# A change to a kernel

A Trainium2 kernel in raw Bass. Each change is traced through the code before it is run; then its result is given, and at the end why.

## The inputs

From the reference program:

~~~python
D_MODEL = 1024
BATCH = 1
SEQ = 512
DEPTH = 2
N_MIXERS = 2
POOL_WINDOWS = (2, 4, 8, 16)
N_POOL_GROUPS = len(POOL_WINDOWS)
POOL_GROUP_DIM = D_MODEL // N_POOL_GROUPS
HEAD_DIM = 64
N_HEADS = D_MODEL // HEAD_DIM
DIL_CONFIGS = ((128, 1), (512, 4), (2048, 16))
N_DIL_GROUPS = len(DIL_CONFIGS)
ATTN_WIDTH = N_HEADS * HEAD_DIM
QKV_WIDTH = N_DIL_GROUPS * 3 * ATTN_WIDTH
D_FF = 2816
MACARON_WEIGHT = 0.5
ALPHA = (2.0 * DEPTH) ** 0.25
BETA = (8.0 * DEPTH) ** -0.25
LN_EPS = 1e-5
MASK_VALUE = -1e30
RET_HEADS = 4
RET_DK = 64
RET_DV = 128
RET_CHUNK = 128
RET_THETA = 10000.0
DSA_HEADS = 8
DSA_KV_HEADS = 2
DSA_DH = 64
DSA_ROT = DSA_DH // 4
ROPE_THETA = 500000.0
IDX_HEADS = 4
IDX_DH = 64
IDX_ROT = IDX_DH // 4
TOPK_MAX = 256
Q_BLOCK = 128
GLA_HEADS = 4
GLA_DK = 64
GLA_DV = 128
GLA_RANK = 16
GLA_TAU = 16.0
GLA_CHUNK = 64
N_BRANCH = 3
RMS_EPS = 1e-6
RET_W = RET_HEADS * RET_DV
DSA_W = DSA_HEADS * DSA_DH
GLA_W = GLA_HEADS * GLA_DV
_drawn_inputs = setup_inputs
def setup_inputs(seed=0):
    out = dict(first_inputs(seed))
    for name, value in second_inputs(seed + 1).items():
        if name != "x":
            out[name + "_2"] = value
    return out
def setup_inputs(seed=0):
    import zlib
    import numpy as np
    out = dict(_drawn_inputs(seed))
    spreads = {}
    factors = {'pre_norm_2': 5.792,
     'post_norm_2': 8.0,
     'gla_w_lr_2': 8.0,
     'gla_b_lr_2': 49.888,
     'w_br_dsa_2': 4.236}
    for name, (base, spread) in spreads.items():
        noise = np.random.default_rng([zlib.crc32(name.encode()), seed]).standard_normal(out[name].shape)
        drawn = base * np.exp(spread * noise) if base else spread * noise
        out[name] = jnp.asarray(drawn.astype(out[name].dtype))
    for name, factor in factors.items():
        out[name] = (out[name] * factor).astype(out[name].dtype)
    return out
~~~

## The kernel

This version passes the check below. Parts that the changes do not touch are left out, as marked.

~~~python
from contextlib import ExitStack, contextmanager
import numpy as np
import concourse.bass as bass
from concourse import mybir
from concourse.alu_op_type import AluOpType as ALU
ACT = mybir.ActivationFunctionType
AX = mybir.AxisListType
F32 = mybir.dt.float32
F32R = mybir.dt.float32r
I32 = mybir.dt.int32
U8 = mybir.dt.uint8
P = 128
# ... lines 13 to 15 left out
KT = D // P
# ... lines 17 to 27 left out
E = 64
# ... lines 29 to 64 left out
        half = rot // 2
        freq = np.zeros(64, f32)
        base = (theta ** (-np.arange(half) * 2.0 / rot)).astype(f32)
        freq[:half] = base
        freq[half:rot] = base
        swap = np.zeros((64, 64), f32)
        for i in range(half):
            swap[i, i + half] = -1.0
            swap[i + half, i] = 1.0
        c["freq_" + name] = np.tile(freq, 2).reshape(P, 1)
        c["swap_" + name] = np.kron(np.eye(2, dtype=f32), swap).T.copy()
    log_g = np.log1p(-np.exp2(-5.0 - np.arange(4, dtype=f32))).astype(f32)
    rel = (np.arange(T)[None, :] - p[:, None]).astype(f32)
    decay = [np.where(rel >= 0, np.exp(lg * np.maximum(rel, 0)), 0.0) for lg in log_g]
    c["decay"] = np.concatenate(decay, axis=1).astype(f32)
    c["causal"] = np.where(p[None, :] > p[:, None], f32(-BIG), f32(0)).astype(f32)
    masks = []
    for l in range(7):
        b = p >> l
        masks.append((b[None, :] % 2 == 1) & (b[:, None] == b[None, :] - 1))
    masks.append(p[:, None] == p[None, :])
    c["level_masks"] = np.concatenate(masks, axis=1).astype(np.int32)
    return c
CONSTANTS = constants()
class Signal:
    def __init__(self, sem):
        self.sem, self.made, self.rolled = sem, 0, None
    def now(self):
        return self.made if self.rolled is None else self.rolled + self.made
    def up(self, ins):
        ins.then_inc(self.sem, 1)
        self.made += 1
        return self.now()
@contextmanager
def rolled(eng, count, raised):
    with eng.Fori(0, count) as i:
        before = {}
        for s, per in raised.items():
            before[s] = (s.made, s.rolled)
            s.rolled = i * per if s.rolled is None else s.rolled + i * per
        yield i
    for s, per in raised.items():
# ... lines 107 to 112 stand in the diff
TAIL = KT + 2
NORM = dict(zsum_ready=1, mean_ready=1, shifted=KT, tail_mm=2, sq_ready=TAIL, sums_ready=2, off_ready=2, off_squared=2, var_part=2, var_ready=2,
            logs=2, std_ready=2, centred=2 * KT, t_ready=2 * KT, x_ready=KT, xh_ready=2 * KT, acts=2 * KT)
POOL_ORDER = (0, 1, 2, 3)
POOL_TILES = tuple(2 * g + m for g in POOL_ORDER for m in range(2))
POOLED = dict(u_ready=KT, mixed=KT, mixed_hi=KT, mixed_lo=KT, y_full=KT, y_hi=KT, y_lo=KT, z_ready=KT + 2)
QUAD_PAIRS = 2 * 4
ATTN_PAIRS = QUADS * QUAD_PAIRS
ATTN = dict(scored=ATTN_PAIRS, near_done=ATTN_PAIRS, sc_ready=3 * ATTN_PAIRS, nbias=2 * ATTN_PAIRS, probs=2 * ATTN_PAIRS, normed=2 * ATTN_PAIRS,
            t_done=3 * ATTN_PAIRS, pt_copied=3 * ATTN_PAIRS, pv_done=ATTN_PAIRS, lin_ev=18 * QUADS,
            qk_low=4 * QUADS, o_hi=2 * QUADS, o_lo=2 * QUADS, z_ready=KT + 2)
MIXER_ORDER = ("idx_q", "idx_k", "ret_q", "ret_k", "ret_v0", "ret_v1", "ret_g0", "ret_g1",
               "dsa_q0", "dsa_q1", "dsa_kv", "dsa_g0", "dsa_g1", "gla_a", "gla_k", "gla_q", "lr", "mix_ret",
               "gla_v0", "gla_v1", "gla_g0", "gla_g1", "mix_dsa", "mix_gla", "out")
FILL = MIXER_ORDER[2:23]
INDEX_PAIRS = 3 * 2
DSA_PAIRS = 4 * 4
RET_STEPS = 2 * 4
ROPES = 3 + 4 + 5
LEVELS = 9
MIXER = dict(scored=DSA_PAIRS, sc_ready=DSA_PAIRS, nbias=DSA_PAIRS, probs=2 * DSA_PAIRS, normed=2 * DSA_PAIRS,
             t_done=DSA_PAIRS, pt_copied=DSA_PAIRS, pv_done=DSA_PAIRS, dsa_out=4,
             lin_ev=2 * 21 + 4 * KT - 2, rot=ROPES, rope_done=ROPES, idx_mm=INDEX_PAIRS, idx_relu=INDEX_PAIRS,
             idx_acc=2 * INDEX_PAIRS, kd_ready=4, ikd_ready=1, dv_turned=1, dv_ready=1,
             br_full=8, br_hi=12, br_lo=12, mixed=24, g_done=4,
             ret_mm=RET_STEPS, st_ready=RET_STEPS, head_done=8, hsq=8, hvar=8, hstd=8, og_done=4,
             lr_mm=2, la_parts=2, la_ready=2, ex_ready=2 * LEVELS * 2, qk_ready=2 * LEVELS * 2,
             lvl_mm=2 * 2 * 10, lvl_cp=2 * 2 * 8, la_next=2 * (LEVELS - 1), so_cp=8,
             e_sq=2 * KT, e_var=2, e_root=2, e_std=2, e_scaled=2 * KT, xh_ready=3 * KT, acts=3 * KT,
             tail_mm=2, o_ev=4, o_sq=TAIL, o_add=WHOLE - 2, o_sum=1, o_var=2, o_root=2, o_std=2, o_scaled=2 * KT, x_out=2 * KT)
class Stage:
    def __init__(self, kind, index, per, base, chunk0):
        self.kind, self.index, self.per, self.base, self.chunk0 = kind, index, per, base, chunk0
        self.index_in_kind = 0
    def at(self, name, n):
        return self.base.get(name, 0) + n
def add(*parts):
    out = {}
    for part in parts:
        for k, v in part.items():
            out[k] = out.get(k, 0) + v
    return out
PRIMED = dict(acc=4, w_lo=8, gate_act=2, hid=2, hid_lo=2, z_ready=4)
SIGNALS = ("acc w_hi w_lo gate_act hid hid_hi hid_lo z_ready zsum_ready mean_ready shifted tail_mm sums_ready off_ready off_squared var_ready logs centred sq_ready "
           "var_part std_ready t_ready x_ready xh_ready acts dve_step act_step "
# ... lines 158 to 161 left out
           "e_sq e_var e_root e_std e_scaled o_ev o_sq o_add o_sum o_var o_root o_std o_scaled x_out ada_mul ada_mm ada_out mod_ready la_next so_cp dv_turned dv_ready dsa_out g_done og_done").split()
class Kernel:
    def __init__(self, nc, dram, stages, ctx):
# ... lines 165 to 176 left out
        self.ones = sb("ones", [P, P])
        self.eps = sb("eps", [P, 6])
# ... lines 179 to 189 left out
        self.zsum, self.std = self.stats[:, 0], self.stats[:, 1]
        self.ps = ctx.enter_context(nc.psum_tensor("ps", [P, 8, T], F32))
        sem = lambda n: ctx.enter_context(nc.semaphore(n))
# ... lines 193 to 195 left out
        self.landed = [[sem(f"landed_{slot}_{part}") for part in ("first", "second")] for slot in ("even", "odd")]
# ... lines 197 to 238 left out
    def part_source(part, i):
        w, k0, k, (first, per), width = part
        col = first + per * i if per else first
# ... lines 242 to 262 left out
    def pool_weights(self, pool):
        s = self.s
        pool.wait_ge(self.setup, 1)
        def split(c, turn, slot, parts, i):
            n = sum(part[2] * part[4] for part in parts)
            raw, hi, lo = (b[:, slot, 0:n] for b in (self.w_raw, self.wh, self.wl))
            first = parts[0][2] * parts[0][4]
# ... lines 270 to 273 left out
            def high(q):
                if (q + 1) * n // 4 > first >= q * n // 4:
# ... lines 276 to 309 left out
    def x_tile(self, pe, st, later=0):
# ... lines 311 to 328 left out
    def act_start(self, act, st):
# ... lines 330 to 335 left out
        def load(first, last):
            for dst, src in consts[first:last]:
                act.dma_start(dst, src).then_inc(self.consts_in, 16)
        act.wait_ge(self.setup, 7)
        self.act_then(act, self.nc.scalar.activation(self.eps[:, 5:6], self.zero[:], ACT.Silu))
# ... lines 341 to 351 left out
        self.act_then(act, self.nc.scalar.activation(self.c_act[:], self.c_act[:], ACT.Silu))
    def dve_start(self, dve, st):
# ... lines 354 to 357 left out
        nc.vector.memset(self.ones[:], 1.0 / D).then_inc(self.setup, 1)
        for i, v in enumerate((LN_EPS, 4 * LN_EPS, RMS_EPS, np.pi / 2, 4 * RMS_EPS)):
            nc.vector.memset(self.eps[:, i:i + 1], v).then_inc(self.setup, 1)
# ... lines 361 to 364 left out
    def pe_start(self, pe, st):
        pe.sem_inc(self.s["acc"].sem, PRIMED["acc"])
        pe.wait_ge(self.setup, 7)
        self.pe_spin(3, 0, 22)
# ... lines 369 to 386 left out
    def half(ap, h, residue=False):
        if residue:
            return ap.rearrange("q (r p) -> q r p", r=4)[:, :, 64 * h:64 * h + 64]
        return ap[:, HALF * h:HALF * (h + 1)]
    TAIL_BANK, OFF_BANK, VAR_BANK = (6, 2), (4, 6), (5, 7)
# ... lines 392 to 398 left out
    def var(self, h):
        return self.ps[:, self.VAR_BANK[h], 0:HALF]
    def rstd(self, h):
        return self.ps[:, self.VAR_BANK[h], HALF:T]
    def tail_square(self, m, h):
        return self.half(self.sq[:, m % 2], h)
    def pe_shift(self, pe, st):
        s = self.s
        pe.wait_ge(s["zsum_ready"].sem, st.at("zsum_ready", 1))
        s["mean_ready"].up(self.nc.tensor.matmul(self.ps[:, self.shift_bank(st)], self.ones[:], self.zsum[:], start=True, stop=True))
    def pe_half_sums(self, pe, st, h, parts=(0, 1, 2)):
        s = self.s
        for what in range(2):
            out, signal = ((self.off(h), "off_ready"), (self.var(h), "var_part"))[what]
            for n in parts:
                if n == 0:
                    pe.wait_ge(s["sums_ready"].sem, st.at("sums_ready", what + 1))
                    part = self.half((self.zsum, self.std)[what], h)
                else:
                    name = ("z_ready", "sq_ready")[what]
                    pe.wait_ge(s[name].sem, st.at(name, WHOLE + 2 * h + n))
                    part = self.tail_square(n - 1, h) if what else self.half(self.x[:, WHOLE + n - 1], h)
                mm = self.nc.tensor.matmul(out, self.ones[:], part, start=n == 0, stop=n == 2)
            if n == 2:
                s[signal].up(mm)
    LAG = 2
    def pe_spin(self, bank, at, n):
        out = self.ps[:, bank, at:at + P]
        for _ in range(n):
            self.nc.tensor.matmul(out, self.ones[:], self.ones[:], start=True, stop=True)
    def pe_first(self, pe, st, residue=False):
        s, c = self.s, st.chunk0
        before = self.stages[self.stages.index(st) - 1]
        if before.kind == "start":
            self.pe_begin(pe, st)
            return
        for h in range(2):
            for step in range(2 * KT):
                for n in range(2):
                    k = step - (self.LAG, KT)[h] * n
# ... lines 439 to 446 stand in the diff
                    if h == 0 and k % 2 == 0:
                        self.wait_chunk(pe, c + n, k // 2)
                    xh, xl = (self.half(a[:, k], h, residue) for a in (self.xh, self.xl))
                    for m in range(2):
                        out = self.half(self.ps[:, 2 * n + m], h, residue)
                        w = slice(k * 256 + m * P, k * 256 + m * P + P)
                        for q, (a, b) in enumerate(((self.wh, xh), (self.wh, xl), (self.wl, xh))):
                            mm = self.nc.tensor.matmul(out, a[:, (c + n) % 2, w], b, start=k == 0 and q == 0, stop=k == KT - 1 and q == 2)
                        if h == 1 and k == KT - 1:
                            s["acc"].up(mm)
                if h == 0 and step == 2:
                    self.pe_half_sums(pe, before, 1)
    def pe_last(self, pe, st, chunks, xs, residue=False, sums=None):
        s = self.s
        xh, xl = xs
        at = 0
        sums = sums or self.pe_half_sums
        for n, (c, k, ready) in enumerate(chunks):
            last = n == len(chunks) - 1
            self.wait_chunk(pe, c)
            if ready:
                ready()
            for m, h in (((0, 0), (1, 0), (0, 1), (1, 1)) if last else ((0, 0), (0, 1), (1, 0), (1, 1))):
                if n == 0 and (m, h) == (0, 0) and "z_ready" in st.per:
                    pe.wait_ge(s["z_ready"].sem, st.at("z_ready", 4))
                out = self.tail_out(h, m, residue)
                for t in range(k):
                    if last and t == 3 and m != h:
                        sums(pe, st, 0, (2,) if h else (0, 1))
                    w = slice(t * 256 + m * P, t * 256 + m * P + P)
                    for q, (a, b) in enumerate(((self.wh, xh), (self.wh, xl), (self.wl, xh))):
                        mm = self.nc.tensor.matmul(out, a[:, c % 2, w], self.half(b(at + t), h, residue),
                                                   start=n == 0 and t == 0 and q == 0, stop=last and t == k - 1 and q == 2)
                if last and h == 0:
                    s["tail_mm"].up(mm)
                if h == 1:
                    s["acc"].up(mm)
            at += k
    def tail_out(self, h, m, residue=False):
        out = self.ps[:, self.TAIL_BANK[h] + m, 0:HALF]
        return out.rearrange("q (r p) -> q r p", r=4) if residue else out
    def dve_norm_sums(self, dve, st, ev, out_done, residue=False):
# ... lines 489 to 493 left out
        s["zsum_ready"].up(nc.vector.tensor_tensor(self.zsum[:], self.x[:, 0], self.x[:, 1], ALU.add))
# ... lines 495 to 499 left out
        def sums(n, src, m):
            out = (self.zsum, self.std)[n]
            if m > 1:
                dve.wait_ge(s["dve_step"].sem, steps[n])
            ins = nc.vector.tensor_tensor(out, src[:, 0] if m == 1 else out, src[:, m], ALU.add)
# ... lines 505 to 526 left out
        s = self.s
        if h == 0:
            dve.wait_ge(s["tail_mm"].sem, st.at("tail_mm", m + 1))
        else:
            dve.wait_ge(s["acc"].sem, out_done(m))
        x = self.half(self.x[:, WHOLE + m], h)
        if residue:
            x = self.by_residue(x)
        s["z_ready"].up(self.nc.vector.scalar_tensor_tensor(x, x, self.residual(st), self.tail_out(h, m, residue), ALU.mult, ALU.add))
    def splits(self, kind, index):
        return (kind, index) != ("ffn", 2 * DEPTH - 1)
    def act_complete(self, act, st):
        norm = self.stages[self.stages.index(st) - 1]
        if norm.kind == "start":
            return
        u = self.ln_of(norm.kind, norm.index)[0]
        for m in range(KT):
            act.wait_ge(self.s["acts"].sem, st.at("acts", 0))
            self.s["x_ready"].up(self.nc.scalar.activation(self.x[:, m], self.x[:, m], ACT.Identity, bias=self.ln[:, 1, u, m:m + 1]))
    def act_norm(self, act, st):
        nc, s = self.nc, self.s
        u, eps = self.ln_of(st.kind, st.index)
        def square(m, h=None):
            if h is None:
                if m < 2:
                    act.wait_ge(s["shifted"].sem, st.at("shifted", WHOLE + m + 1))
                else:
                    act.wait_ge(s["z_ready"].sem, st.at("z_ready", m + 1))
                out, src = self.squares[:, m], self.x[:, m]
            else:
                act.wait_ge(s["z_ready"].sem, st.at("z_ready", WHOLE + 2 * h + m + 1))
                out, src = self.tail_square(m, h), self.half(self.x[:, WHOLE + m], h)
            s["sq_ready"].up(nc.scalar.activation(out, src, ACT.Square))
        def square_off(h):
            act.wait_ge(s["off_ready"].sem, st.at("off_ready", h + 1))
            s["off_squared"].up(nc.scalar.activation(self.half(self.zsum, h), self.off(h), ACT.Square))
        def rstd(h, step):
            v = self.half(self.zsum, h)
            if step == 0:
                act.wait_ge(s["var_ready"].sem, st.at("var_ready", h + 1))
                s["logs"].up(nc.scalar.activation(v, v, ACT.Ln, bias=self.eps[:, eps:eps + 1]))
# ... lines 568 to 577 stand in the diff
            if self.splits(st.kind, st.index):
                hi, full, _ = self.split_views(st, m, h)
                s["xh_ready"].up(nc.scalar.activation(hi, full, ACT.Identity, bias=bias))
            else:
                x = self.half(self.x[:, m], h)
                s["x_ready"].up(nc.scalar.activation(x, x, ACT.Identity, bias=bias))
        self.act_complete(act, st)
# ... lines 585 to 591 stand in the diff
        def first(turn):
            for m in range(KT):
                tile(m, 0)
                if m == 1:
                    square(0, 1)
                    square(1, 1)
                if m == 4:
# ... lines 599 to 613 stand in the diff
        for m in range(KT):
            self.act_entry_high(act, enter, m, 0)
        for m in range(KT):
            tile(m, 1)
        self.act_entry_root(act, enter, 1)
        for m in range(KT):
            self.act_entry_high(act, enter, m, 1)
    def split_views(self, st, m, h):
        residue = (st.kind, st.index) == self.BEFORE_ATTN
        full = self.half(self.x[:, m], h)
        return self.half(self.xh[:, m], h, residue), self.by_residue(full) if residue else full, self.half(self.xl[:, m], h, residue)
    BEFORE_ATTN = ("ffn", 2)
    def dve_norm(self, dve, st, tail):
        nc, s = self.nc, self.s
        splits = self.splits(st.kind, st.index)
        u = self.ln_of(st.kind, st.index)[0]
        def variance(h):
            dve.wait_ge(s["off_squared"].sem, st.at("off_squared", h + 1))
            dve.wait_ge(s["var_part"].sem, st.at("var_part", h + 1))
            v = self.half(self.zsum, h)
            s["var_ready"].up(nc.vector.tensor_tensor(v, self.var(h), v, ALU.subtract))
        def centre(m, h):
            if m >= WHOLE:
                dve.wait_ge(s["z_ready"].sem, st.at("z_ready", WHOLE + 2 * h + m - WHOLE + 1))
            x = self.half(self.x[:, m], h)
            s["centred"].up(nc.vector.tensor_tensor(x, x, self.off(h), ALU.subtract))
        def scale(m, h):
            if m == 0:
                dve.wait_ge(s["std_ready"].sem, st.at("std_ready", h + 1))
            dve.wait_ge(s["centred"].sem, st.at("centred", KT * h + m + 1))
            x = self.half(self.x[:, m], h)
            s["t_ready"].up(nc.vector.scalar_tensor_tensor(x, x, self.ln[:, 0, u, m:m + 1], self.rstd(h), ALU.mult, ALU.mult))
        def low(m, h):
            if not splits:
                return
# ... lines 649 to 665 stand in the diff
                    tail(0, 1)
                    tail(1, 1)
                if m == 5:
                    variance(1)
                if m > 5:
                    centre(2 * m - 12, 1)
                    centre(2 * m - 11, 1)
            low(KT - 1, 0)
            for m in range(4, KT):
                centre(m, 1)
            for m in range(KT):
                scale(m, 1)
                if m:
                    low(m - 1, 1)
            low(KT - 1, 1)
            return
        enter = self.stages[self.stages.index(st) + 1]
        def square(m, h):
            dve.wait_ge(s["x_ready"].sem, st.at("x_ready", KT + KT * h + m + 1))
            x = self.half(self.x[:, m], h)
            s["e_sq"].up(nc.vector.tensor_tensor(self.half(self.squares[:, m], h), x, x, ALU.mult))
        def tiles(h):
            for m in range(KT + 2):
                if m < KT:
# ... lines 690 to 714 stand in the diff
        return self.ps[:, self.ENTRY_BANK[h], 0:HALF]
    def entry_std(self, h):
        return self.ps[:, self.ENTRY_BANK[h], HALF:T]
    def pe_entry(self, pe, st):
        s, c = self.s, st.chunk0
        before = self.stages[self.stages.index(st) - 1]
        for h in range(2):
            if h == 0 and before.kind == "ffn":
                self.pe_spin(0, 0, 0)
            for m in range(KT):
                pe.wait_ge(s["e_sq"].sem, st.at("e_sq", KT * h + m + 1))
                mm = self.nc.tensor.matmul(self.entry_mean(h), self.ones[:], self.half(self.squares[:, m], h), start=m == 0, stop=m == KT - 1)
            s["e_var"].up(mm)
            if h:
                self.pe_spin(2, 0, 14)
            if h == 0:
                pe.wait_ge(s["lin_ev"].sem, st.at("lin_ev", 0))
                self.pe_spin(0, 0, 14)
            for step in range(2 * KT):
                for n, width in ((0, 256), (1, P)):
                    k = step - (self.LAG, KT)[h] * n
                    if not 0 <= k < KT:
                        continue
                    if n == 0:
                        pe.wait_ge(s["acts"].sem, st.at("acts", KT * h + k + 1))
                    elif k == h == 0 and before.kind == "ffn":
                        pe.wait_ge(s["centred"].sem, before.at("centred", 2 * KT))
                    if h == 0 and k % 2 == 0:
                        self.wait_chunk(pe, c + n, k // 2)
                    xh, xl = (self.half(a[:, k], h) for a in (self.xh, self.xl))
                    for m in range(width // P):
                        out = self.half(self.ps[:, self.IDX_K_BANK if n else m], h)
                        w = slice(k * width + m * P, k * width + m * P + P)
                        for q, (a, b) in enumerate(((self.wh, xh), (self.wh, xl), (self.wl, xh))):
                            mm = self.nc.tensor.matmul(out, a[:, (c + n) % 2, w], b, start=k == 0 and q == 0, stop=k == KT - 1 and q == 2)
                        if h == 1 and k == KT - 1:
                            s["acc"].up(mm)
# ... lines 752 to 767 stand in the diff
            dve.wait_ge(s["xh_ready"].sem, st.at("xh_ready", KT * h + m + 1))
            s["acts"].up(nc.vector.scalar_tensor_tensor(self.half(self.xl[:, m], h), self.half(self.mx_h[:, m], h), self.mod[:, n, m:m + 1],
                                                        self.half(self.xh[:, m], h).bitcast(F32), ALU.add, ALU.subtract))
        dve.wait_ge(s["e_std"].sem, st.at("e_std", h + 1))
        for m in range(KT):
            s["e_scaled"].up(nc.vector.scalar_tensor_tensor(self.half(self.mx_h[:, m], h), self.half(self.x[:, m], h), self.mod[:, n, KT + m:KT + m + 1],
                                                            self.entry_std(h), ALU.mult, ALU.mult))
            if m:
                low(m - 1)
        low(KT - 1)
    EXIT_BANK = (4, 5)
    def exit_mean(self, h):
        return self.ps[:, self.EXIT_BANK[h], 0:HALF]
    def exit_std(self, h):
        return self.ps[:, self.EXIT_BANK[h], HALF:T]
    def pe_exit_sums(self, pe, st, h, parts=(0, 1, 2)):
        s = self.s
        for n in parts:
            if n == 0:
                pe.wait_ge(s["o_sum"].sem, st.at("o_sum", 1))
                part = self.half(self.std, h)
            else:
                pe.wait_ge(s["o_sq"].sem, st.at("o_sq", WHOLE + 2 * h + n))
                part = self.tail_square(n - 1, h)
            mm = self.nc.tensor.matmul(self.exit_mean(h), self.ones[:], part, start=n == 0, stop=n == 2)
        if n == 2:
            s["o_var"].up(mm)
    def act_exit(self, act, st):
        nc, s = self.nc, self.s
        enter = self.stages[self.stages.index(st) + 1]
        def tail_square(m, h):
            act.wait_ge(s["o_ev"].sem, st.at("o_ev", 2 * h + m + 1))
# ... lines 800 to 806 stand in the diff
        for m in range(WHOLE):
            act.wait_ge(s["acc"].sem, self.acc(self.chunk_of(st, "out", m // 2), m % 2))
            t = s["lin_ev"].up(nc.scalar.activation(self.mx_o[:, m], self.ps[:, m % 2], ACT.Copy, scale=0.5))
            act.wait_ge(s["lin_ev"].sem, t)
# ... lines 811 to 817 stand in the diff
        root(0)
        if enter.kind == "end":
            tail_square(0, 1)
            tail_square(1, 1)
            root(1)
            return
        for m in range(KT):
            entry_square(m, 0)
            if m == 1:
                tail_square(0, 1)
                tail_square(1, 1)
            if m == 5:
                root(1)
        self.act_entry_root(act, enter, 0)
        for m in range(KT):
            self.act_entry_high(act, enter, m, 0)
        for m in range(KT):
            entry_square(m, 1)
        self.act_entry_root(act, enter, 1)
        for m in range(KT):
            self.act_entry_high(act, enter, m, 1)
    def dve_exit(self, dve, st):
        nc, s, n = self.nc, self.s, st.index
        enter = self.stages[self.stages.index(st) + 1]
        def tail(m, h):
            if h == 0:
                dve.wait_ge(s["tail_mm"].sem, st.at("tail_mm", m + 1))
# ... lines 845 to 853 stand in the diff
            if m >= WHOLE:
                dve.wait_ge(s["o_ev"].sem, st.at("o_ev", 2 * h + m - WHOLE + 1))
            t = s["o_scaled"].up(nc.vector.tensor_tensor(o, o, self.exit_std(h), ALU.mult))
            dve.wait_ge(s["o_scaled"].sem, t)
            s["x_out"].up(nc.vector.scalar_tensor_tensor(x, o, self.mod[:, n, 2 * KT + m:2 * KT + m + 1], x, ALU.mult, ALU.add))
        for m in range(1, WHOLE):
            dve.wait_ge(s["o_sq"].sem, st.at("o_sq", m + 1))
            if m > 1:
                dve.wait_ge(s["o_add"].sem, st.at("o_add", m - 1))
            ins = nc.vector.tensor_tensor(self.std[:], self.sq[:, 0] if m == 1 else self.std[:], self.sq[:, m % 2], ALU.add)
# ... lines 864 to 885 stand in the diff
        g, u, d = (self.dram[f"ffn{half + 1}_w_{k}"][i] for k in ("gate", "up", "down"))
        pairs = [self.halves(w, 0, KT, (0, 256), 256) for w in (g, u)]
        down, k0 = [], 0
        for mp in range(2):
            k0 = 0
            for k in DOWN_PARTS:
                down.append(self.halves(d, k0, k, (256 * mp, 512), 256))
                k0 += k
        norm = dict(NORM)
        if n == 0:
            norm["x_ready"] = 0
        if not self.splits("ffn", n):
            norm.update(xh_ready=0, acts=0, x_ready=3 * KT)
        return add(FFN, norm), [(FT // 2, pairs), (2, down)]
    def memory_ffn(self, own):
        self.hid_h = self.sb("hid_h", [P, FT, T], F32R, own)
        self.hid_l = self.sb("hid_l", [P, FT, T], F32R, own)
        self.sg = self.sb("sg", [P, 2, T], F32, own)
        self.after_hidden = self.nc.sbuf_base
        self.ada_raw = (self.sb("ada_raw", [P, 2, ADA_GROUP], F32, own), self.stats)
    def pe_ffn(self, pe, st):
        s, c0, ps = self.s, st.chunk0, self.ps
        ada = self.with_ada(st)
        self.pe_first(pe, st)
        if ada:
            self.pe_ada(pe, 0, 7)
        with rolled(pe, FT // 2 - 1, {s["acc"]: 4, **({s["ada_mm"]: 1} if ada else {})}) as i:
            for part, (c, freed) in enumerate(((c0 + 2, "gate_act"), (c0 + 3, "hid_lo"))):
                for m in range(2):
                    pe.wait_ge(s[freed].sem, st.at(freed, m + 1) + 2 * i)
                    self.product(pe, c % 2, KT, 256, m * P, ps[:, 2 * part + m], self.x_parts(),
                                 before=self.arrival(pe, c + 2 * i, KT) if m == 0 else None)
            if ada:
                self.pe_ada(pe, i + 1, 7)
        if ada:
            pe.wait_ge(s["ada_out"].sem, FT // 2)
        c1 = c0 + FT
        xs = (lambda t: self.hid_h[:, t, :]), (lambda t: self.hid_l[:, t, :])
        def ready(k):
            return lambda: pe.wait_ge(s["hid_lo"].sem, st.at("hid_lo", k))
        for pair in range(3):
# ... lines 927 to 943 left out
        if not self.splits(st.kind, st.index):
            self.pe_half_sums(pe, st, 1)
            self.pe_entry(pe, self.stages[self.stages.index(st) + 1])
    def act_ffn(self, act, st):
# ... lines 948 to 965 left out
        if self.mixes and not self.splits(st.kind, st.index):
# ... lines 967 to 970 left out
    def dve_ffn(self, dve, st):
# ... lines 972 to 989 left out
        if self.mixes and not self.splits(st.kind, st.index):
# ... lines 991 to 1007 left out
    def act_then(self, act, ins):
        act.wait_ge(self.s["act_step"].sem, self.s["act_step"].up(ins))
    def out_chunks(self, w):
        return (2, [self.halves(w, 0, KT, (256 * mp, 512), 256) for mp in range(2)])
    def pe_out(self, pe, st, c1, xs, before=None, residue=False, begun=0):
# ... lines 1013 to 1042 left out
        s, ps = self.s, self.ps
# ... lines 1044 to 1061 left out
    def act_pool(self, act, st):
        nc, s, ps = self.nc, self.s, self.ps
# ... lines 1064 to 1075 left out
        def scale(j):
            self.wait_group(act, st, j)
            for m in range(2):
                n, y = POOL_TILES[2 * j + m], ps[:, 2 * j + m]
                t = s["y_full"].up(nc.scalar.activation(y, y, ACT.Copy, scale=self.pool_scale[:, n:n + 1]))
# ... lines 1081 to 1089 left out
        scale(0)
        scale(1)
        high(3)
        scale(2)
        scale(3)
        self.act_norm(act, st)
    def dve_pool(self, dve, st):
        nc, s, ps = self.nc, self.s, self.ps
# ... lines 1098 to 1141 left out
    Q_SCALE = -E ** -0.5
# ... lines 1143 to 1181 left out
        nc, s, ps = self.nc, self.s, self.ps
# ... lines 1183 to 1204 left out
        nc, s, ps = self.nc, self.s, self.ps
# ... lines 1206 to 1227 left out
        nc, s, ps = self.nc, self.s, self.ps
# ... lines 1229 to 1248 left out
    def act_attn_probs(self, act, st, i, hh):
# ... lines 1250 to 1253 left out
        s["probs"].up(self.nc.scalar.activation(self.at_pr[:, hh], self.at_sc[:, hh], ACT.Exp, scale=-1.0,
                                                bias=self.at_nb[:, i % 2, hh:hh + 1], accum_out=self.at_den[:, i % 2, hh:hh + 1]))
# ... lines 1256 to 1276 left out
    def dve_attn_norm(self, dve, st, i, hh):
# ... lines 1278 to 1280 left out
        self.dve_then(dve, nc.vector.reciprocal(rd, self.at_den[:, i % 2, hh:hh + 1]))
# ... lines 1282 to 1321 left out
    def pe_attn_project(self, pe, st, tile, first=0):
        for j in range(first, self.tile_chunks(tile)):
# ... lines 1324 to 1378 left out
        self.pe_out(pe, st, c1, self.heads_out(), before=lambda t: pe.wait_ge(s["o_lo"].sem, st.at("o_lo", t + 1)), residue=True, begun=KT - 1)
    def act_attn_half(self, act, st, tile, j, m):
        s = self.s
        c, at = self.tile_chunk(tile) + j, tile % 2
        src = self.ps[:, self.attn_bank(tile, j, m)]
        act.wait_ge(s["acc"].sem, self.acc(st.chunk0 + c, m))
        scale = 1.0
        if j < 3:
            dst = self.at_qk0[:, m, at] if j == 0 else (self.at_q, self.at_k)[m][:, j - 1, at]
            scale = 1.0 if m else self.Q_SCALE
# ... lines 1389 to 1392 left out
        s["lin_ev"].up(self.nc.scalar.activation(dst, src, ACT.Copy, scale=scale))
# ... lines 1394 to 1397 left out
    def act_attn(self, act, st):
# ... lines 1399 to 1404 left out
        for i in range(ATTN_PAIRS + 1):
# ... lines 1406 to 1412 left out
            first = sum(self.attn_halves(4 * tile + k) for k in range(at))
            for n in range(first, first + self.attn_halves(i)):
# ... lines 1415 to 1424 left out
    def dve_attn_qk_low(self, dve, st, tile, parts=(0, 1)):
# ... lines 1426 to 1437 left out
        nc, s, ps = self.nc, self.s, self.ps
# ... lines 1439 to 1489 left out
    def dve_ada_sum(self, dve, j):
# ... lines 1491 to 1493 left out
        for k in range(KT):
# ... lines 1495 to 1500 left out
            else:
                dve.wait_ge(s["ada_mul"].sem, t)
                ins = v.scalar_tensor_tensor(total, raw, c, total, ALU.mult, ALU.add)
            t = s["ada_mul"].up(ins)
    def pe_ada(self, pe, j, bank):
        s = self.s
        pe.wait_ge(s["ada_mul"].sem, KT * j + KT)
        for m in range(ADA_GROUP // P):
            mm = self.nc.tensor.matmul(self.ps[:, bank, m:m + 1], self.sq[:, 0, m * P:(m + 1) * P], self.ones[:, 0:1], start=True, stop=True)
# ... lines 1510 to 1515 left out
    def dve_modulation(self, dve):
        nc, s, mod = self.nc, self.s, self.mod
        dve.wait_ge(s["ada_out"].sem, FT // 2 + 1)
        scale, gate = mod[:, :, KT:2 * KT], mod[:, :, 2 * KT:3 * KT]
        s["mod_ready"].up(nc.vector.scalar_tensor_tensor(scale, scale, 1.0, self.norms[:, 0], ALU.add, ALU.mult))
# ... lines 1521 to 1560 left out
        def at(name, slot, shape, dt=F32):
            return self.nc.alloc_sbuf_tensor_at(name, shape, dt, offset=base + slot * T * 4)
# ... lines 1563 to 1570 left out
        self.st = at("st_a", 28, [P, 2, T]), at("st_b", 36, [P, 2, T])
# ... lines 1572 to 1585 left out
    def chunk_of(self, st, name, at=0):
# ... lines 1587 to 1592 left out
    def piece(self, slot, stride, c0, out, xs, ks, first=True, last=True):
        xh, xl = xs
        for t in ks:
            w = slice(t * stride + c0, t * stride + c0 + P)
            for q, (a, b) in enumerate(((self.wh, xh), (self.wh, xl), (self.wl, xh))):
                mm = self.nc.tensor.matmul(out, a[:, slot, w], b(t), start=first and t == ks[0] and q == 0,
# ... lines 1599 to 1613 left out
    def pe_project_pieces(self, pe, st, name, at=0, before=None):
# ... lines 1615 to 1673 left out
    def pe_project(self, pe, st, name, mp=0, at=0, before=None, halves=(0, 1), between=None):
# ... lines 1675 to 1697 left out
    def act_evict(self, act, st, name, m):
        s, ps = self.s, self.ps[:, m]
        act.wait_ge(s["acc"].sem, self.acc(self.chunk_of(st, name), m))
        b, what, q = name[:3], name[4], (2 if name[-1] == "1" else 0) + m
        func, scale = ACT.Copy, 1.0
# ... lines 1703 to 1706 left out
        elif name in ("gla_g0", "gla_g1"):
            act.wait_ge(s["mixed"].sem, st.at("mixed", 8))
            act.wait_ge(s["g_done"].sem, st.at("g_done", max(q - 1, 0)))
            dst, func, scale = self.mx_sg[:, m], ACT.Tanh, 0.5
# ... lines 1711 to 1716 left out
        elif b == "dsa":
            dst, scale = self.dq[:, q], self.Q_SCALE
        elif b == "idx":
            dst = self.iq[:, m]
        else:
            if name == "gla_q":
                act.wait_ge(s["br_lo"].sem, st.at("br_lo", 4))
                scale = E ** -0.5
            dst = dict(ret_q=self.rq, ret_k=self.rk, gla_q=self.gq, gla_k=self.gk)[name][:, m]
        s["lin_ev"].up(self.nc.scalar.activation(dst, ps, func, scale=scale))
    def act_low_rank(self, act, st):
        s = self.s
        for tt in range(2):
            act.wait_ge(s["lr_mm"].sem, st.at("lr_mm", tt + 1))
            s["lin_ev"].up(self.nc.scalar.activation((self.gf[:], self.z1)[tt], self.ps[:, tt], ACT.Identity,
                                                     bias=self.lr_b[:, st.index, tt:tt + 1]))
        act.wait_ge(s["lin_ev"].sem, st.at("lin_ev", self.lin("lr") + 1))
        self.act_log_part(act, self.gf[:])
    def act_log_part(self, act, z):
        nc, part = self.nc, self.la_part
        self.act_then(act, nc.scalar.activation(part, z, ACT.Abs))
        self.act_then(act, nc.scalar.activation(part, part, ACT.Exp, scale=-1.0))
        self.s["la_parts"].up(nc.scalar.activation(part, part, ACT.Ln, bias=1.0))
    def act_gate(self, act, st, name, n):
# ... lines 1741 to 1746 left out
        s["lin_ev"].up(self.nc.scalar.activation(self.mx_sg[:, n % 2], self.ps[:, n % 2], ACT.Tanh, scale=0.5))
# ... lines 1748 to 1796 left out
        src, table, half = self.rope_tile(name)
# ... lines 1798 to 1833 left out
    def act_waves(self, act, st, table):
# ... lines 1835 to 1837 left out
        self.act_then(act, nc.scalar.activation(cos, ang, ACT.Abs))
        self.s["waves"].up(nc.scalar.activation(cos, cos, ACT.Sin, scale=-1.0, bias=self.eps[:, 3:4]))
        self.s["waves"].up(nc.scalar.activation(ang, ang, ACT.Sin))
    SCORE_AT = {1: 0, 2: 256, 3: 640}
# ... lines 1842 to 1851 left out
    def act_index_pair(self, act, st, u):
        s, width = self.s, (u // 2 + 2) * P
        act.wait_ge(s["idx_mm"].sem, st.at("idx_mm", u + 1))
        both = self.ps[:, 6:8, 0:width]
        s["idx_relu"].up(self.nc.scalar.activation(both, both, ACT.Relu, scale=E ** -0.5))
    def dve_index_pair(self, dve, st, u):
        nc, s = self.nc, self.s
        qt, p = u // 2 + 1, u % 2
        width, at = (qt + 1) * P, self.SCORE_AT[qt]
        out = self.score[:, at:at + width]
        dve.wait_ge(s["idx_relu"].sem, st.at("idx_relu", u + 1))
        for hh in range(2):
# ... lines 1864 to 1867 left out
            else:
                ins = nc.vector.scalar_tensor_tensor(out, src, w, out, ALU.mult, ALU.add)
# ... lines 1870 to 1929 left out
    def act_pair_probs(self, act, st, i):
# ... lines 1931 to 1934 left out
        for hh in range(2):
            s["probs"].up(self.nc.scalar.activation(self.d_pr[:, hh, 0:width], self.d_sc[:, hh, 0:width], ACT.Exp, scale=-1.0,
                                                    bias=self.d_nb[:, i % 2, hh:hh + 1], accum_out=self.d_den[:, i % 2, hh:hh + 1]))
    def dve_pair_scores(self, dve, st, i):
# ... lines 1939 to 1944 left out
        bias = self.causal[:] if qt == 0 else self.score[:, self.SCORE_AT[qt]:self.SCORE_AT[qt] + width]
        sc = self.d_sc[:, :, 0:width]
        t = s["sc_ready"].up(nc.vector.scalar_tensor_tensor(sc, bias.unsqueeze(1).to_broadcast([P, 2, width]), -1.0 if qt == 0 else 1.0,
# ... lines 1948 to 1950 left out
    def dve_pair_norm(self, dve, st, i):
# ... lines 1952 to 1954 left out
        self.dve_then(dve, nc.vector.reciprocal(self.d_rd[:, i % 2], self.d_den[:, i % 2]))
# ... lines 1956 to 1990 left out
    def act_head_scales(self, act, st, n):
        s = self.s
        for m in (n, n + 1):
            act.wait_ge(s["hvar"].sem, st.at("hvar", m + 1))
            hs = self.sq[:, m % 2]
            t = s["act_step"].up(self.nc.scalar.activation(hs, self.ps[:, self.var_bank(m)], ACT.Ln, scale=float(D // P), bias=self.eps[:, 2:3]))
        act.wait_ge(s["act_step"].sem, t)
        for m in (n, n + 1):
            hs = self.sq[:, m % 2]
            s["hstd"].up(self.nc.scalar.activation(hs, hs, ACT.Exp, scale=-0.5))
    def act_head_scale(self, act, st, n):
        s, hs, four = self.s, self.sq[:, n % 2], 4.0 if n >= 4 else 1.0
        act.wait_ge(s["hvar"].sem, st.at("hvar", n + 1))
        eps = self.eps[:, 4:5] if n >= 4 else self.eps[:, 2:3]
        self.act_then(act, self.nc.scalar.activation(hs, self.ps[:, self.var_bank(n)], ACT.Ln, scale=four * (D // P), bias=eps))
        s["hstd"].up(self.nc.scalar.activation(hs, hs, ACT.Exp, scale=-0.5))
    def pe_head(self, pe, st, n):
# ... lines 2008 to 2013 left out
        s["hvar"].up(self.nc.tensor.matmul(self.ps[:, self.var_bank(n)], self.ones[:], self.sq[:, n % 2], start=True, stop=True))
# ... lines 2015 to 2065 left out
        nc, s, ps = self.nc, self.s, self.ps
# ... lines 2067 to 2080 left out
        for n, (j, i, w, at) in enumerate(todo):
# ... lines 2082 to 2088 left out
    def act_exps(self, act, st, tt, l):
# ... lines 2090 to 2099 left out
        for odd, src in ((1, self.gf[:]), (0, self.gr[:])):
            s["ex_ready"].up(nc.scalar.activation(self.blocks(self.gx[:, l % 2], l, odd), self.blocks(src, l, odd), ACT.Exp, scale=1 / 16))
# ... lines 2102 to 2147 left out
        nc, s, ps = self.nc, self.s, self.ps
# ... lines 2149 to 2163 left out
    def pe_mixer(self, pe, st):
        s, ps = self.s, self.ps
# ... lines 2166 to 2243 left out
        enter = self.stages[self.stages.index(st) + 1]
        if enter.kind == "mixer":
            self.pe_entry(pe, enter)
# ... lines 2247 to 2250 left out
        s, ps, name = self.s, self.ps, "mix_gla"
# ... lines 2252 to 2278 left out
    def act_mixer(self, act, st):
        nc, s, ps = self.nc, self.s, self.ps
# ... lines 2281 to 2289 left out
        s["lin_ev"].up(nc.scalar.activation(self.iw[:], ps[:, 1, 0:P].rearrange("p (r w) -> p r w", r=4)[:, :, 0:4], ACT.Copy, scale=0.5))
# ... lines 2291 to 2367 left out
    def act_last_gate(self, act, st, m):
# ... lines 2369 to 2371 left out
        s["lin_ev"].up(self.nc.scalar.activation(self.mx_sg[:, m % 4], self.ps[:, m % 2], ACT.Tanh, scale=0.5))
# ... lines 2373 to 2384 left out
        nc, s, ps = self.nc, self.s, self.ps
# ... lines 2386 to 2491 left out
        for st in self.stages:
# ... lines 2493 to 2562 left out
~~~

## The check

Each version is built for the chip and then run in the instruction-level simulator with its race detector on. The run must end, and the outputs must be finite and agree with the reference within bounds. A version can fail by a data race, a semaphore race, a deadlock, NaN or inf, wrong values, a read of memory that it has not written, or a refusal by the build. The simulator fills memory that was never written with NaN and refuses most reads of bytes that still belong to an earlier tile. The race detector takes semaphore waits and drains, with what follows from them, as order. Queue order serves between TensorE's matmuls and transposes, except in the row-tile case below; on another engine it does not order a compute instruction's write after an earlier compute instruction's read, whatever the distance. It also counts as data races, when nothing orders them, two engines on one PSUM bank and 32-partition quadrant, reads included; two matmuls from different row tiles of one tiling mode into one bank and quadrant; and two Pool instructions in which different Q7 cores both read or both write the same 16 partitions, the cores being counted from each operand's start partition. A wait on an engine's compute instruction covers its earlier compute instructions. Most reads of SBUF or PSUM bytes last written under another tensor's name are refused, padding included.

## Change 1, to the kernel above

~~~diff
--- before.py
+++ after.py
@@ -107,6 +107,8 @@
         made, outer = before[s]
         assert s.made == made + per, (s.sem, s.made - made, per)
         s.made, s.rolled = made + per * count, outer
+AHEAD = 5
+LOG_EXP = "natural_log_exp_and_others"
 FFN = dict(gate_act=FT, hid=FT, hid_hi=FT, hid_lo=FT, z_ready=KT + 2)
 HALF = T // 2
 WHOLE = KT - 2
@@ -439,8 +441,6 @@
                     if not 0 <= k < KT:
                         continue
                     if n == 0:
-                        if h == 0 and k < 2:
-                            self.pe_spin(self.VAR_BANK[1], 0, 5)
                         pe.wait_ge(s["acts"].sem, st.at("acts", KT * h + k + 1 - 2 * KT))
                     if (h, n, k) == (0, 1, 0):
                         pe.wait_ge(s["z_ready"].sem, st.at("z_ready", 0))
@@ -568,10 +568,6 @@
             if step == 1:
                 act.wait_ge(s["logs"].sem, st.at("logs", h + 1))
                 s["std_ready"].up(nc.scalar.activation(self.rstd(h), v, ACT.Exp, scale=-0.5))
-        def root(h):
-            act.wait_ge(s["var_ready"].sem, st.at("var_ready", h + 1))
-            v = self.half(self.zsum, h)
-            s["logs"].up(nc.scalar.activation(v, v, ACT.Sqrt, bias=self.eps[:, eps:eps + 1]))
         def tile(m, h):
             act.wait_ge(s["t_ready"].sem, st.at("t_ready", KT * h + m + 1))
             bias = self.ln[:, 1, u, m:m + 1]
@@ -585,7 +581,7 @@
         for m in range(WHOLE):
             square(m)
         splits = self.splits(st.kind, st.index)
-        self.act_then(act, nc.scalar.activation(self.eps[:, 5:6], self.ones[:, 0:1], ACT.Ln if splits else ACT.Sqrt))
+        nc.scalar.preload_act_table_set(LOG_EXP)
         square(0, 0)
         square(1, 0)
         square_off(0)
@@ -599,15 +595,13 @@
                     square_off(1)
                 if m >= 5:
                     turn(m - 5)
+        for step in range(2):
+            rstd(0, step)
+        first(lambda step: rstd(1, step) if step < 2 else None)
         if splits:
-            for step in range(2):
-                rstd(0, step)
-            first(lambda step: rstd(1, step))
             for m in range(KT):
                 tile(m, 1)
             return
-        root(0)
-        first(lambda step: root(1) if step == 0 else None)
         enter = self.stages[self.stages.index(st) + 1]
         self.act_tables(act, enter)
         self.act_entry_root(act, enter, 0)
@@ -649,17 +643,19 @@
             dve.wait_ge(s["xh_ready"].sem, st.at("xh_ready", KT * h + m + 1))
             high, full, lo = self.split_views(st, m, h)
             s["acts"].up(nc.vector.scalar_tensor_tensor(lo, full, self.ln[:, 1, u, m:m + 1], high.bitcast(F32), ALU.add, ALU.subtract))
-        def invert(h):
-            dve.wait_ge(s["logs"].sem, st.at("logs", h + 1))
-            s["std_ready"].up(nc.vector.reciprocal(self.rstd(h), self.half(self.zsum, h)))
         tail(0, 0)
         tail(1, 0)
+        dve.wait_ge(s["off_ready"].sem, st.at("off_ready", 1))
+        centre(0, 0)
+        centre(1, 0)
         variance(0)
+        for m in range(2, AHEAD):
+            centre(m, 0)
         if splits:
             for m in range(KT):
-                centre(m, 0)
-            for m in range(KT):
                 scale(m, 0)
+                if m + AHEAD < KT:
+                    centre(m + AHEAD, 0)
                 if m:
                     low(m - 1, 0)
                 if m == 1:
@@ -690,25 +686,19 @@
                     scale(m, h)
                 if m >= 2:
                     square(m - 2, h)
+                if h == 0 and m + AHEAD < KT:
+                    centre(m + AHEAD, 0)
                 if (m, h) == (1, 0):
                     tail(0, 1)
                     tail(1, 1)
                 if (m, h) == (5, 0):
                     variance(1)
-        centre(0, 0)
-        centre(1, 0)
-        invert(0)
-        for m in range(2, KT):
-            centre(m, 0)
         tiles(0)
         for m in range(KT):
             centre(m, 1)
         dve.wait_ge(s["mod_ready"].sem, 2)
-        self.dve_entry_invert(dve, enter, 0)
         self.dve_entry_tiles(dve, enter, 0)
-        invert(1)
         tiles(1)
-        self.dve_entry_invert(dve, enter, 1)
         self.dve_entry_tiles(dve, enter, 1)
     ENTRY_BANK, IDX_K_BANK = (3, 4), 6
     def entry_mean(self, h):
@@ -752,16 +742,15 @@
     def act_entry_root(self, act, st, h):
         s = self.s
         act.wait_ge(s["e_var"].sem, st.at("e_var", h + 1))
-        s["e_root"].up(self.nc.scalar.activation(self.half(self.zsum, h), self.entry_mean(h), ACT.Sqrt, bias=self.eps[:, 2:3]))
+        v = self.half(self.zsum, h)
+        t = s["e_root"].up(self.nc.scalar.activation(v, self.entry_mean(h), ACT.Ln, bias=self.eps[:, 2:3]))
+        act.wait_ge(s["e_root"].sem, t)
+        s["e_std"].up(self.nc.scalar.activation(self.entry_std(h), v, ACT.Exp, scale=-0.5))
     def act_entry_high(self, act, st, m, h):
         s = self.s
         act.wait_ge(s["e_scaled"].sem, st.at("e_scaled", KT * h + m + 1))
         s["xh_ready"].up(self.nc.scalar.activation(self.half(self.xh[:, m], h), self.half(self.mx_h[:, m], h), ACT.Identity,
                                                    bias=self.mod[:, st.index, m:m + 1]))
-    def dve_entry_invert(self, dve, st, h):
-        s = self.s
-        dve.wait_ge(s["e_root"].sem, st.at("e_root", h + 1))
-        s["e_std"].up(self.nc.vector.reciprocal(self.entry_std(h), self.half(self.zsum, h)))
     def dve_entry_tiles(self, dve, st, h):
         nc, s, n = self.nc, self.s, st.index
         def low(m):
@@ -800,7 +789,10 @@
             s["o_sq"].up(nc.scalar.activation(self.tail_square(m, h), self.half(self.mx_o[:, WHOLE + m], h), ACT.Square))
         def root(h):
             act.wait_ge(s["o_var"].sem, st.at("o_var", h + 1))
-            s["o_root"].up(nc.scalar.activation(self.half(self.zsum, h), self.exit_mean(h), ACT.Sqrt, bias=self.eps[:, 2:3]))
+            v = self.half(self.zsum, h)
+            t = s["o_root"].up(nc.scalar.activation(v, self.exit_mean(h), ACT.Ln, bias=self.eps[:, 2:3]))
+            act.wait_ge(s["o_root"].sem, t)
+            s["o_std"].up(nc.scalar.activation(self.exit_std(h), v, ACT.Exp, scale=-0.5))
         def entry_square(m, h):
             act.wait_ge(s["x_out"].sem, st.at("x_out", KT * h + m + 1))
             s["e_sq"].up(nc.scalar.activation(self.half(self.squares[:, m], h), self.half(self.x[:, m], h), ACT.Square))
@@ -811,7 +803,7 @@
             if m >= 2:
                 act.wait_ge(s["o_add"].sem, st.at("o_add", max(1, m - 2)))
             s["o_sq"].up(nc.scalar.activation(self.sq[:, m % 2], self.mx_o[:, m], ACT.Square))
-        self.act_then(act, nc.scalar.activation(self.eps[:, 5:6], self.ones[:, 0:1], ACT.Sqrt))
+        nc.scalar.preload_act_table_set(LOG_EXP)
         act.wait_ge(s["o_sum"].sem, st.at("o_sum", 1))
         tail_square(0, 0)
         tail_square(1, 0)
@@ -845,9 +837,6 @@
             else:
                 dve.wait_ge(s["acc"].sem, self.acc(self.chunk_of(st, "out", 3), m))
             s["o_ev"].up(nc.vector.tensor_scalar(self.half(self.mx_o[:, WHOLE + m], h), self.tail_out(h, m), 0.5, None, ALU.mult))
-        def invert(h):
-            dve.wait_ge(s["o_root"].sem, st.at("o_root", h + 1))
-            s["o_std"].up(nc.vector.reciprocal(self.exit_std(h), self.half(self.zsum, h)))
         def tile(m, h):
             o, x = self.half(self.mx_o[:, m], h), self.half(self.x[:, m], h)
             dve.wait_ge(s["o_std"].sem, st.at("o_std", h + 1))
@@ -864,22 +853,18 @@
             s["o_sum" if m == WHOLE - 1 else "o_add"].up(ins)
         tail(0, 0)
         tail(1, 0)
-        invert(0)
         for m in range(KT):
             tile(m, 0)
             if m == 1:
                 tail(0, 1)
                 tail(1, 1)
-        invert(1)
         if enter.kind == "end":
             for m in range(KT):
                 tile(m, 1)
             return
-        self.dve_entry_invert(dve, enter, 0)
         self.dve_entry_tiles(dve, enter, 0)
         for m in range(KT):
             tile(m, 1)
-        self.dve_entry_invert(dve, enter, 1)
         self.dve_entry_tiles(dve, enter, 1)
     def stage_ffn(self, n):
         i, half = divmod(n, 2)
~~~

### Trace

1. Hunks in order.
   - Constants: `AHEAD = 5` and `LOG_EXP` are added.
   - `pe_first`: the five-matmul `pe_spin` into `VAR_BANK[1]` (bank 7) goes; the wait on `acts` stays.
   - `act_norm`: `root` (Sqrt) goes. The dummy activation into `eps[:, 5:6]`, with its `act_then` wait, becomes `preload_act_table_set(LOG_EXP)`. Both kinds of stage use `rstd` (Ln, then Exp into banks 5 and 7).
   - `dve_norm`: `invert` goes; `centre(0, 0)` and `centre(1, 0)` move ahead of `variance(0)` behind a new wait on `off_ready`; later centres run five tiles ahead.
   - Entry: `act_entry_root` makes `e_root` by Ln and `e_std` by Exp into `entry_std`; `dve_entry_invert` goes with its calls.
   - Exit: the same for `o_root` and `o_std`, and `invert` goes.

2. `pe_first`. The removed spin had no wait and no signal. The consumer's `pe.wait_ge(s["acts"].sem, ...)` remains directly above the product matmuls, and those write `2 * n + m`, banks 0 to 3. No ordering is lost here.

3. `rstd` counts. `logs=2` and `std_ready=2` in `NORM`. Step 0 raises `logs` once per half, step 1 raises `std_ready` once per half, for h = 0 and 1: two each. The non-split path formerly raised `logs` from ACT and `std_ready` from VectorE, also two each. The lambda guards `step < 2`, because `turn` is called for m = 5, 6, 7 with 0, 1, 2. In the split path the old call `first(lambda step: rstd(1, step))` passed step 2 too, for which `rstd` does nothing; the totals agree.

4. Does the Ln-then-Exp pair on ACT carry a wait? `act.wait_ge(s["logs"].sem, st.at("logs", h + 1))` stands before the Exp. Ln reads and writes `zsum` after `var_ready`, and VectorE's read of `var(h)` in bank 5 or 7 precedes that signal, so the Exp's write into the other half of that bank is ordered behind it.

5. Can the non-split stage hang? ACT at m = 5 does `tile(5, 0)` and then `rstd(1, 0)`, which needs `var_ready` 2. VectorE issues `variance(1)` at (5, 0), after `scale(5, 0)` and `square(3, 0)`; the latter needs only tile 3's `x_ready`. `variance(1)` needs `off_squared` 2, which ACT raises inside `first` by m = 5. At m = 6 `rstd(1, 1)` follows tile 6, fed by `scale(6, 0)`. No cycle appears.

6. Centre order. The sequence is 0, 1, variance, 2, 3, 4, then `scale(0)`, 5, `scale(1)`, 6, `scale(2)`, 7. `scale(m)` waits for `centred` m + 1, and centres finish in index order, so the count names the right tile. In the split path m = 6 does centres 0 and 1 of half 1, m = 7 does 2 and 3, and the loop from 4 finishes: 16 in all, equal to `2 * KT`. Half 0 has reached 8 by m = 2.

7. What ordered the first centres before? Formerly every `centre(m, 0)` followed `variance(0)`, whose first line is `dve.wait_ge(s["off_squared"].sem, st.at("off_squared", h + 1))`. That held VectorE until ACT had finished `square_off(0)`. Now `centre(0, 0)` and `centre(1, 0)` follow only `dve.wait_ge(s["off_ready"].sem, st.at("off_ready", 1))`.

8. What do the two engines touch after that count? ACT's `square_off(0)` waits `off_ready` 1 too, then runs `nc.scalar.activation(self.half(self.zsum, h), self.off(h), ACT.Square)`. VectorE runs `tensor_tensor(x, x, self.off(h), ALU.subtract)`. Both read `self.off(0)`. Its definition is left out, but `pe_half_sums` gives it as a matmul output, and TensorE writes PSUM only; `OFF_BANK = (4, 6)` names bank 4. In any event it is the same operand on both sides, hence the same bank and the same four quadrants.

9. Does another signal order them? Between `off_ready` and the first centre VectorE has no other wait, because `centre` waits `z_ready` only for `m >= WHOLE` (6). The earlier `tail(1, 0)` wait is on `tail_mm`, raised before `off_ready`. In the other direction, ACT before `square_off(0)` issues `square(0, 0)`, `square(1, 0)` and the preload, whose waits are on `z_ready`; neither it nor they wait on `centred`. One increment therefore releases both engines at once. The Trainium skill's PSUM page states that ScalarE and VectorE reading one bank and quadrant together raise `PSUM_COLLISION`, reads against reads included, and can return wrong data. The check counts the same pair as a data race.

10. Is the pair present in every norm stage? The moved lines stand before `if splits:`, so split and non-split stages both have it. For h = 1 all centres still follow `variance(1)`; only half 0 is exposed, through tiles 0 and 1.

11. Remaining places, briefly. `e_root` and `e_std` are two each; the Ln result is waited for by `act.wait_ge(s["e_root"].sem, t)`. Is ACT's overwrite of `zsum` ordered after its own earlier Exp read? `e_var` depends on `e_sq`, those on `x_ready` and so on scales that waited `std_ready`: ordered in the norm-to-entry path. From the exit, `x_out` follows the wait on `o_std`. ACT's write to `entry_std` (banks 3 and 4) follows `e_var`, raised by the last sum matmul into that bank. The exit pair has the same form in banks 4 and 5. The consumer waits `e_std` and `o_std` are unchanged.

12. The preload names a table set holding both exp and ln. How the builder treats that call is not printed, so nothing is rested on it. ScalarE may write PSUM as fp32, and the new Exp operands are fp32.

13. Weighing. Counts and cycles close. The unordered reads of `off(0)` in steps 7 to 9 are certain on any schedule in terms of order, and are met at the first norm stage with such tiles. The forecast is a data race on the PSUM bank of `off(0)` between ACT's `square_off(0)` and VectorE's `centre(0, 0)`.

Verdict before the run: it fails with a data race (chance of passing: 4 in 100).

### Result

The version failed with a data race.

~~~text
PsumBankConflict: PSUM bank conflict (core 0): Activation READ(ps) and the earlier DVE READ(ps) both use PSUM bank 4, partitions 0-31, and nothing orders them: the earlier instruction is DVE instruction #196 and engine Activation is only synchronized with DVE instructions through #194.
Prior Instruction I-22871 : DVE TensorTensor out=[dt.float32@x_set+512:[[4096, 128], [1, 256]]] in=[dt.float32@x_set+512:[[4096, 128], [1, 256]], dt.float32@ps_set+2048:[[4096, 128], [1, 256]]] op=AluOpType.subtract  update:S[centred]++1
Current Instruction I-20197 : ACT Activation wait:S[off_ready]>=1 out=[dt.float32@stats_set:[[1024, 128], [1, 256]]] in=[dt.float32@ps_set+2048:[[4096, 128], [1, 256]], 0, 1, 0] func=ActivationFunctionType.Square  update:S[off_squared]++1
~~~

## Trying a fix

Steps 7 to 9 found this: DVE #196, a `centre` before `variance(0)`, and ACT's `square_off(0)` both read `off(0)` in bank 4, with ACT ordered only through #194. The early centres must wait for `off_squared` instead of `off_ready`, while staying ahead of `var_part`.

~~~diff
--- before.py
+++ after.py
@@ -646,5 +646,5 @@
         tail(0, 0)
         tail(1, 0)
-        dve.wait_ge(s["off_ready"].sem, st.at("off_ready", 1))
+        dve.wait_ge(s["off_squared"].sem, st.at("off_squared", 1))
         centre(0, 0)
         centre(1, 0)
~~~

`square_off(0)` raises `off_squared` after its read of bank 4, so both early centres follow it, and the matmul behind `off_ready` too. No count changes. ACT needs nothing from `centred` to reach that point, so no cycle appears. Half 1 already follows `variance(1)`. The remaining risk is a fault hidden later: the table preload, or the new Ln and Exp pairs at entry and exit. Their printed order closes, so a pass is likely. Chance of passing: 80 in 100.

The patched version passed the check.

The run confirms that waiting for `off_squared` orders both early centres after ACT's read; the patched version was not run on a chip. The patch cures the fault. It gives up the overlap of `centre(0, 0)` and `centre(1, 0)` with `square_off(0)`, and keeps them ahead of the wait on `var_part`. No other printed centre needs mending. The preload and the new Ln and Exp pairs passed with the rest, but no run tested them alone.

## Why change 1 failed

In the passing kernel every half-0 centre stood after `variance(0)`, whose wait on `off_squared` held VectorE until ACT's read had completed. The deciding rule is the check's, and the Trainium skill's PSUM page states it too: two engines on one bank and quadrant at once collide, reads against reads included. By that page, overlapping reads on a chip raise `PSUM_COLLISION` and mostly return wrong data. No chip run of this kernel is shown.

The trace in hindsight. The forecast was right in kind, bank and cause. Step 13 named `centre(0, 0)`; the message's `x_set+512` is tile 1, so it reports `centre(1, 0)`, the other centre that was moved. Both come after DVE #194, the last instruction that ACT is ordered behind, so `centre(0, 0)` was unordered as well and step 13 holds. Steps 7 to 9 decided it, and they hold. Step 8 worked without the left-out definition of `off`, from `OFF_BANK` and `pe_half_sums`; the message confirms bank 4. Step 12 left open how the builder treats `preload_act_table_set(LOG_EXP)`; the patched version keeps that call and passes, so build and simulator accept it. The same pass bears out, for the simulator, the counts and the absence of a cycle in steps 3 to 6 and the entry and exit orders of step 11, since the patch changes one wait and leaves the place and order of every centre alone.

To carry over. When one engine's access to a PSUM bank, even a read, is moved ahead of a wait, check whether that wait was what kept it from another engine's access to the same bank and quadrant, reads included; two readers released by one semaphore count are not ordered with each other by that count.
